# A change to a kernel

A Trainium2 kernel in raw Bass. Each change is traced through the code before it is run; then its result is given, and at the end why.

## The inputs

From the reference program:

~~~python
D_MODEL = 1024
BATCH = 1
SEQ = 256
DEPTH = 2
GRID_W = 64
CTX_LEN = 256
EPS = 1e-6
NEG_INF = -1e30
NA_HEADS = 8
NA_HEAD_DIM = 64
NA_WIDTH = NA_HEADS * NA_HEAD_DIM
NA_KH = 8
NA_KW = 16
SGU_GROUPS = 8
SGU_WIDTH = D_MODEL - NA_WIDTH
SGU_GROUP_DIM = SGU_WIDTH // SGU_GROUPS
SGU_CHUNK = 128
HYB_IN = 3 * NA_WIDTH + 2 * SGU_WIDTH
RET_HEADS = 8
RET_QK_DIM = D_MODEL // RET_HEADS
RET_V_DIM = 2 * RET_QK_DIM
RET_QK_WIDTH = RET_HEADS * RET_QK_DIM
RET_V_WIDTH = RET_HEADS * RET_V_DIM
RET_CHUNK = 128
RET_IN = 2 * RET_QK_WIDTH + 2 * RET_V_WIDTH
ROPE_BASE = 10000.0
D_FF = 2816
CONV_W = 3
N_EVEN = (DEPTH + 1) // 2
N_ODD = DEPTH // 2
N_META = 16
A_HEADS = 4
A_WIDTH = D_MODEL
A_HEAD_DIM = A_WIDTH // A_HEADS
A_CHUNK = 64
B_WIDTH = D_MODEL
B_BLOCKS = 8
B_BLOCK_DIM = B_WIDTH // B_BLOCKS
B_CONV = 4
LRU_C = 8.0
C_HEADS = D_MODEL // 128
C_QK_DIM = D_MODEL // (2 * C_HEADS)
C_V_DIM = 2 * C_QK_DIM
ROT_DIM = C_QK_DIM // 4
ROPE_THETA = 500000.0
Q_BLOCK = 128
def setup_inputs(seed=0):
    out = dict(first_inputs(seed))
    for name, value in second_inputs(seed + 1).items():
        if name != "x":
            out[name + "_2"] = value
    return out
def setup_inputs(seed=0):
    import zlib
    import numpy as np
    out = dict(_drawn_inputs(seed))
    spreads = {}
    factors = {'na_rpb': 21.572,
     'ffn_conv_b': 3.295,
     'lru_conv_b_2': 3.748,
     'lru_b_r_2': 64.0,
     'lru_b_i_2': 63.764,
     'c_lambda_2': 8.0,
     'c_subln_2': 3.688}
    for name, (base, spread) in spreads.items():
        noise = np.random.default_rng([zlib.crc32(name.encode()), seed]).standard_normal(out[name].shape)
        drawn = base * np.exp(spread * noise) if base else spread * noise
        out[name] = __import__('jax').numpy.asarray(drawn.astype(out[name].dtype))
    for name, factor in factors.items():
        out[name] = (out[name] * factor).astype(out[name].dtype)
    return out
~~~

## The kernel

This version passes the check below. Parts that the changes do not touch are left out, as marked.

~~~python
from contextlib import ExitStack
import math
import numpy as np
import concourse.bass as bass
from concourse import mybir
F32 = mybir.dt.float32
F32R = mybir.dt.float32r
ALU = mybir.AluOpType
ACT = mybir.ActivationFunctionType
AX = mybir.AxisListType
P = 128
D = 1024
DC = D // P
SEQ = 256
CTX = 256
META = 16
T1 = CTX + SEQ
T2 = META + SEQ
LAT = CTX
# ... lines 20 to 22 left out
FFH = 11
MLH = 16
# ... lines 25 to 29 left out
    at, n = {}, 0
# ... lines 31 to 36 left out
        at[name] = n
# ... lines 38 to 48 left out
PROJ = [
# ... lines 50 to 54 left out
    Proj("ffn0_in0", FFH, 8, 2, T1), Proj("ffn0_out0", 8, FFH, 1, T1),
    Proj("ffn0_in1", FFH, 8, 2, T1), Proj("ffn0_out1", 8, FFH, 1, T1),
    Proj("ret_k", 4, 8, 2, T1), Proj("ret_q", 4, 8, 2, SEQ), Proj("ret_v", 8, 8, 2, T1, kind="tok"),
    Proj("ret_g", 8, 8, 2, SEQ, kind="pair", freed_by="act"), Proj("ret_out", 8, 16, 1, SEQ),
    Proj("ffn1_in0", FFH, 8, 2, SEQ), Proj("ffn1_out0", 8, FFH, 1, SEQ),
    Proj("ffn1_in1", FFH, 8, 2, SEQ), Proj("ffn1_out1", 8, FFH, 1, SEQ),
# ... lines 61 to 63 left out
    Proj("mlp0_in0", 8, 8, 2, T2), Proj("mlp0_out0", 8, MLH, 1, T2),
    Proj("mlp0_in1", 8, 8, 2, T2), Proj("mlp0_out1", 8, MLH, 1, T2),
# ... lines 66 to 69 left out
    Proj("mlp1_in0", 8, 8, 2, SEQ), Proj("mlp1_out0", 8, MLH, 1, SEQ),
    Proj("mlp1_in1", 8, 8, 2, SEQ), Proj("mlp1_out1", 8, MLH, 1, SEQ),
# ... lines 72 to 74 left out
    half, before = {"act": 0, "dve": 0}, None
# ... lines 76 to 80 left out
        before = before if p.solo else None
# ... lines 82 to 118 left out
        with eng.Fori(0, pairs) as i:
            for b in range(2):
                body(Step(p, i, first + b))
    for s in range(first + 2 * pairs, p.n):
        body(Step(p, None, s))
def stack_kernel(nc, t, out, layers):
    proj = _number(layers)
    ctx = ExitStack()
    with ctx:
        base = 16512
        def at(name, shape, offset, dt=F32):
            assert offset + 4 * int(np.prod(shape[1:])) <= 229344 - base, name
            return nc.alloc_sbuf_tensor_at(name, shape, dt, offset=base + offset)
        KB = 1024
        w_raw = at("w_raw", [P, 2, SLOT], 0)
        w_hi = at("w_hi", [P, 2, SLOT], 16 * KB, F32R)
        w_lo = at("w_lo", [P, 2, SLOT], 32 * KB, F32R)
        X = at("X", [P, DC, T1], 48 * KB)
        HB = 4352 * 4
        h0 = 64 * KB
        c0 = h0 + 2 * HB
        at_const = [c0]
        def const(name, shape):
            t = at(name, shape, at_const[0])
            at_const[0] += (4 * int(np.prod(shape[1:])) + 31) // 32 * 32
            return t
        vec = const("vec", [P, NVEC])
        ident = const("ident", [P, P])
        ones = const("ones", [P, P])
        swap_ret = const("swap_ret", [P, P])
        swap_c = const("swap_c", [P, P])
        head_sel = const("head_sel", [P, 4, P])
        one_row = const("one_row", [P, T2])
        rope_ret = const("rope_ret", [P, 2, SEQ])
        cvec = at("cvec", [P, DC, 62], at_const[0])
        rope_c = const("rope_c", [P, 2, T2])
        dist = const("dist", [P, SEQ])
# ... lines 156 to 166 stand in the diff
        sq = at("sq", [P, 2, T1], nt0 + 2 * KB)
        root = at("root", [P, T1], nt0 + 6 * KB)
        rstd = at("rstd", [P, T1], nt0 + 8 * KB)
        nt = at("nt", [P, 2, T1], nt0 + 10 * KB)
        n32 = at("n32", [P, 2, T1], nt0 + 14 * KB)
# ... lines 172 to 178 stand in the diff
        rstd2 = at("rstd2", [P, T2], A + 92 * KB)
# ... lines 180 to 189 stand in the diff
        hid2 = at("hid2", [P, 2, 2, T2], A + 72 * KB)
        g_sb = at("g_sb", [P, 4, T1], A + 16 * KB)
        u_sb = at("u_sb", [P, 4, T1], A + 52 * KB)
        v_sb = at("v_sb", [P, 4, 512], A)
        k_sb = at("k_sb", [P, 4, T1], A + 24 * KB)
        q_sb = at("q_sb", [P, 4, T1], A + 32 * KB)
        rpb = at("rpb", [P, 8, 6, GRID_W], A + 40 * KB)
        sgu_w = at("sgu_w", [P, 8, P], A + 52 * KB)
        sgu_b = at("sgu_b", [P, 4, P], A + 56 * KB)
        gT = at("gT", [P, 4, 512], A + 62 * KB)
        sgu_x = at("sgu_x", [P, 512], A + 70 * KB)
        s_sb = at("s_sb", [P, 2, 2, T1], A + 8 * KB)
        pT = at("pT", [P, 2, 2, 4, SEQ], A + 60 * KB)
        SG_hi, SG_lo = at("SGhi", [P, 4, T1], A + 16 * KB, F32R), at("SGlo", [P, 4, T1], A + 52 * KB, F32R)
# ... lines 204 to 220 stand in the diff
        og = at("og", [P, 8, T2], A + 26 * KB)
        xb = at("xb", [P, 8, T2], A + 35 * KB)
        gate = at("gate", [P, 8, T2], A + 44 * KB)
        vT = at("vT", [P, 3, D], A + 53 * KB)
        l_t1 = at("l_t1", [P, 2, T2], A + 78 * KB - 256)
        IF = at("IF", [P, 12, T2], A + 65 * KB)
        c_mask = at("c_mask", [P, 2, T2], A + 80 * KB)
        lru_w = at("lru_w", [P, 2, 8, P], A + 84 * KB)
        m0, m1 = h0 + 8 * 4 * T2, h0 + HB + 8 * 4 * T2
        m_Dk = at("m_Dk", [P, 3, T2], m0)
        m_P = at("m_P", [P, 3, T2], m0 + 12 * T2)
        m_E = at("m_E", [P, T2], m0 + 24 * T2)
        m_ad = at("m_ad", [P, T2], m0 + 28 * T2)
        m_h = at("m_h", [P, 2, T2], m1)
        m_sqr = at("m_sqr", [P, 2, T2], m1 + 8 * T2)
        m_rt = at("m_rt", [P, 2, T2], m1 + 16 * T2)
        l_e2 = at("l_e2", [P, 2, T2], m1 + 24 * T2)
        cq = at("cq", [P, 8, T2], A)
        ck = at("ck", [P, 8, T2], A + 9 * KB)
        cvF = at("cvF", [P, 8, T2], A + 18 * KB)
        cvT = at("cvT", [P, 3, D], A + 27 * KB)
        c_sb = at("c_sb", [P, 3, 2, T2], A + 39 * KB)
        cP = at("cP", [P, 2, 3, SEQ], A + 46 * KB)
        c_rope = at("c_rope", [P, 2, 2, T2], A + 53 * KB)
        co = at("co", [P, 4, SEQ], A + 58 * KB)
        csq = at("csq", [P, 2, SEQ], A + 62 * KB)
        crt = at("crt", [P, 4, SEQ], A + 64 * KB)
        c_table = at("c_table", [P, 2, T2], A + 69 * KB)
        wk = ctx.enter_context(nc.psum_tensor("wk", [P, 4, 512], F32))
        acc = ctx.enter_context(nc.psum_tensor("acc", [P, 4, 512], F32))
        sems = {}
        def sem(name):
            sems[name] = ctx.enter_context(nc.semaphore(name))
            return sems[name]
        w_loaded = [sem("w_loaded0"), sem("w_loaded1")]
        hi_done, lo_done = sem("w_hi_done"), sem("w_lo_done")
        acc_ready = sem("acc_ready")
# ... lines 258 to 296 left out
        def split_hi(act, st, halves=(0, 1)):
# ... lines 298 to 304 left out
            for i, (a, b) in enumerate(((0, q.cut), (q.cut, q.width))):
                if i in halves:
                    act.activation(w_hi[:, r, a:b], w_raw[:, r, a:b], ACT.Copy).then_inc(hi_done, 1)
# ... lines 308 to 317 left out
        def split_first(eng):
            q = layers[0]
            for i, (a, b) in enumerate(((0, q.cut), (q.cut, q.width))):
                if eng is nc.scalar:
                    eng.wait_ge(w_loaded[0], 16)
                    eng.activation(w_hi[:, 0, a:b], w_raw[:, 0, a:b], ACT.Copy).then_inc(hi_done, 1)
# ... lines 324 to 335 left out
        def project(pe, name, x_hi, x_lo, need=None, after=None, fill=None, ks=None):
            p = proj[name]
            if fill and not after:
                after = lambda s: None
            def slot(st):
                r = st.parity()
                if p.solo:
                    pass
                elif st.i is not None or st.s >= 2:
                    pe.wait_ge(freed[p.freed_by], p.freed0 + st.s - 1)
                elif p.bank_of[st.s]:
                    pe.wait_ge(freed[p.bank_of[st.s][0]], p.bank_of[st.s][1])
                order = [(c, k) for c in range(p.tiles) for k in range(p.K)]
                first = need is not None and st.i is None and st.b == 0
                last = p.K - 1
                if first:
                    order.sort(key=lambda ck: (ks or range(p.K)).index(ck[1]))
                    last = order[-1][1]
                for j, (c, k) in enumerate(order):
                    o = acc_tile(p, r, c)
                    if p.solo and k == 0 and c % (p.tiles // 2) == 0:
                        solo_bank(pe, p, st.s, c // (p.tiles // 2))
                    if c == 0:
                        if k in (0, p.half):
                            pe.wait_ge(lo_done, 2 * st.s + (2 * p.slot0 + (1 if k == 0 else 2)))
                        if first:
                            need(k)
                    if p.kind == "tok":
                        w = slice(k * 256, k * 256 + 256)
                        toks = slice(P * c, P * c + P)
                        pe.matmul(o, x_hi(k)[:, toks], w_hi[:, r, w], start=k == 0, stop=False)
                        pe.matmul(o, x_hi(k)[:, toks], w_lo[:, r, w], start=False, stop=False)
                        mm = pe.matmul(o, x_lo(k)[:, toks], w_hi[:, r, w], start=False, stop=k == last)
                    else:
                        w = slice((k * p.C + c) * P, (k * p.C + c + 1) * P)
                        pe.matmul(o, w_hi[:, r, w], x_hi(k), start=k == 0, stop=False)
                        pe.matmul(o, w_hi[:, r, w], x_lo(k), start=False, stop=False)
                        mm = pe.matmul(o, w_lo[:, r, w], x_hi(k), start=False, stop=k == last)
                    if k == last:
                        mm.then_inc(acc_ready, 1)
                    if fill:
                        fill(st.s, j)
            each_slot(pe, p, slot, peel=True, after=after)
# ... lines 379 to 438 left out
        def act_ada_pair(act, i):
# ... lines 440 to 442 left out
            act.activation(ada_rows[0][:, i % 2, :], wk[:, 1 + i % 2, 0:256], ACT.Copy).then_inc(ada_staged, 1)
        def act_ada(act, first, last):
            for s in range(first, last):
                n, a, b, _ = ada_group(s - ADA_FIRST)
                act.wait_ge(ada_used, s + 1)
                if s - ADA_FIRST == b - 1:
                    if n >= 1:
                        act.wait_ge(ada_done, ADA_PAIRS + n)
                    act.activation(ada_rows[1][:, 0, :], wk[:, 2, 0:256], ACT.Copy).then_inc(ada_staged, 1)
# ... lines 452 to 454 left out
        def pe_ada_first(pe):
            pe.wait_ge(s_cvec, 1)
            for i in range(ADA_PAIRS):
# ... lines 458 to 465 left out
                for c in range(2):
                    o = wk[:, 3, 0:32].rearrange("p (j x) -> p j x", j=2)[:, :, 4 * i + 2 * c:4 * i + 2 * c + 2]
                    mm = pe.matmul(o, ada_rows[0][:, i % 2, c * P:(c + 1) * P],
# ... lines 469 to 478 left out
        def pe_ada_close(pe, g):
# ... lines 480 to 483 left out
            for c in range(2):
                o = wk[:, 3, x:x + 4 * w].rearrange("p (j x) -> p j x", x=4)[:, :, 2 * c:2 * c + 2]
                mm = pe.matmul(o, ada_rows[1][:, 0, c * P:(c + 1) * P], V("pad", 0, 2 * w).rearrange("p (j s) -> p j s", s=2),
# ... lines 487 to 502 left out
        def dve_plain(dve, name, after=None):
# ... lines 504 to 548 left out
        NORMS = [(T1, 0, BOTH, ada_gain(0, 0), ada_shift(0, 0)), (T1, 0, BOTH, ada_gain(0, 2), ada_shift(0, 3)),
                 (T1, 0, BOTH, ada_gain(1, 0), ada_shift(1, 0)), (SEQ, LAT, ONLY, ada_gain(1, 2), ada_shift(1, 3))]
# ... lines 551 to 555 left out
        n32_ready, hhi_ready, h_ready = sem("norm_out_ready"), sem("h_hi_ready"), sem("h_ready")
# ... lines 557 to 571 left out
                    return
                p = proj[("ab_out1", "mlp0_out1", None, "mlp1_out1")[j - 5]]
                eng.wait_ge(freed["dve"], p.freed0 + c // p.C + 1)
            if j == 4:
                eng.wait_ge(s_meta, 5 * 16)
        def squares_of(j):
            return (sq4, None, root4) if j == 4 else (sq2, sq2_acc, root2)
        def pe_norm(pe, j, between=None):
            n = NORMS[j][0]
            for c in range(DC):
                pe.wait_ge(nsq_ready, DC * j + c + 1)
                pe.matmul(wk[:, 0, 0:n], ones[:, :], sq[:, c % 2, 0:n], start=c == 0, stop=c == DC - 1)\
                    .then_inc(nsq_used, 1)
                if between:
                    between(c)
        def act_norm(act, j, meanwhile=None, between=None):
            n, x0, groups, gain, shift = NORMS[j]
            if j == 0:
                act.wait_ge(s_vec, 16)
            for c in range(DC):
                x_ready_for(act, j, c)
                if c >= 2:
                    act.wait_ge(nsq_used, DC * j + c - 1)
                act.activation(sq[:, c % 2, 0:n], X[:, c, x0:x0 + n], ACT.Square).then_inc(nsq_ready, 1)
                if between:
                    between(c)
            act.wait_ge(nsq_used, DC * (j + 1))
            act.activation(root[:, 0:n], wk[:, 0, 0:n], ACT.Sqrt, bias=V("eps"), scale=1.0 / D).then_inc(root_ready, 1)
            if meanwhile:
                meanwhile()
            act.wait_ge(s_gain, (4, 6, 8, 9)[j])
            for c in range(DC):
                act.wait_ge(nt_ready, DC * j + c + 1)
                if c >= 2:
                    act.wait_ge(h_ready, DC * j + c - 1)
                for i, (s, a, b) in enumerate(groups):
                    kw = {} if shift is None else {"bias": shift(s, c)}
# ... lines 609 to 615 stand in the diff
            dve.reciprocal(rstd[:, 0:n], root[:, 0:n]).then_inc(rstd_ready, 1)
            if meanwhile:
                meanwhile()
# ... lines 619 to 625 stand in the diff
                    dve.wait_ge(n32_ready, DC * j + c - 1)
                dve.tensor_tensor(nt[:, c % 2, 0:n], X[:, c, x0:x0 + n], rstd[:, 0:n], ALU.mult).then_inc(nt_ready, 1)
                if c >= 1:
                    lo(c - 1)
            lo(DC - 1)
        WIDTH = {4: T2, 5: T2, 6: T2, 7: SEQ, FINAL: SEQ}
        def act_scaled(act, j, c):
            sq2, sq2_acc, root2 = squares_of(j)
            x_ready_for(act, j, c)
            act.wait_ge(nsq_used, DC * j + c - 1 if c >= 2 else DC * j)
            if j == FINAL:
                x = X[:, c, CTX:T1]
                act.activation(sq2[:, c % 2, 0:SEQ], x, ACT.Square).then_inc(nsq_ready, 1)
                act.activation(last[:, c, :], x, ACT.Identity, scale=NORMS[j][3](0, c)).then_inc(hhi_ready, 1)
                return
            n = WIDTH[j]
            x = X[:, c, T1 - n:T1]
            act.activation(sq2[:, c % 2, 0:n], x, ACT.Square).then_inc(nsq_ready, 1)
            act.activation(H_hi[T2][:, c, 0:n], x, ACT.Identity, scale=NORMS[j][3](0, c)).then_inc(hhi_ready, 1)
        def dve_scaled(dve, j, c):
            n = WIDTH[j]
            dve.wait_ge(hhi_ready, DC * j + c + 1)
            dve.scalar_tensor_tensor(H_lo[T2][:, c, 0:n], X[:, c, T1 - n:T1], NORMS[j][3](0, c),
                                     H_hi[T2][:, c, 0:n].bitcast(F32), ALU.mult, ALU.subtract).then_inc(h_ready, 1)
        def pool_square_sum(pool, j):
            sq2, sq2_acc, root2 = squares_of(j)
            n = WIDTH[j]
            for c in range(1, DC - 2):
                pool.wait_ge(nsq_ready, DC * j + c + 1)
                if c > 1:
                    pool.wait_ge(nsq_used, DC * j + c)
                pool.tensor_tensor(sq2_acc[:, 0:n], sq2[:, 0, 0:n] if c == 1 else sq2_acc[:, 0:n], sq2[:, c % 2, 0:n], ALU.add)\
                    .then_inc(nsq_used, 2 if c == 1 else 1)
        def pe_square_chunk(pe, j, c):
            sq2, sq2_acc, root2 = squares_of(j)
            n = WIDTH[j]
            pe.wait_ge(nsq_ready, DC * j + c + 1)
# ... lines 663 to 682 left out
        def final_norm(eng, by_pool):
            eng.wait_ge(rstd_ready, FINAL + 1)
            for c in range(DC):
                if (c in BY_POOL) == by_pool:
                    eng.wait_ge(hhi_ready, DC * FINAL + c + 1)
# ... lines 688 to 694 left out
        def act_first_norm(act):
            def hi(i):
                act.wait_ge(s_gain, i + 1)
                for c in (2 * i, 2 * i + 1):
# ... lines 699 to 702 left out
                    act.activation(n32[:, c % 2, a:b], nt[:, c % 2, a:b], ACT.Identity, scale=ada_gain(0, 0)(s, c),
                                   bias=ada_shift(0, 0)(s, c)).then_inc(n32_ctx, 1)
                for c in (2 * i, 2 * i + 1):
                    act.wait_ge(n32_ctx, c + 1)
                    act.wait_ge(n32_ready, c + 1)
                    act.activation(H_hi[T1][:, c, :], n32[:, c % 2, :], ACT.Copy).then_inc(hhi_ready, 1)
# ... lines 709 to 718 left out
            hi(0)
            act_ada_pair(act, 2)
            hi(1)
            split_first(act)
            act_ada_pair(act, 3)
            hi(2)
            hi(3)
        def dve_first_norm(dve):
# ... lines 727 to 741 left out
            for i in range(4):
                dve_mod_first(dve, i)
                dve.wait_ge(s_gain, i + 1)
                for c in (2 * i, 2 * i + 1):
                    dve.wait_ge(nt_ready, c + 1)
                    if c >= 2:
                        dve.wait_ge(hhi_ready, c - 1)
                    s, a, b = BOTH[1]
                    dve.tensor_scalar(n32[:, c % 2, a:b], nt[:, c % 2, a:b], ada_gain(0, 0)(s, c), ada_shift(0, 0)(s, c),
# ... lines 751 to 755 left out
                for c in (2 * i, 2 * i + 1):
                    dve.wait_ge(hhi_ready, c + 1)
                    dve.tensor_tensor(H_lo[T1][:, c, :], n32[:, c % 2, :], H_hi[T1][:, c, :].bitcast(F32),
# ... lines 759 to 761 left out
        def h_need(pe, j):
            return lambda k: pe.wait_ge(h_ready, DC * j + k + 1)
        RES = [(T1, 0, BOTH, (0, 1), "hyb_out"), (T1, 0, BOTH, (0, 3), "ffn0_out1"),
               (SEQ, LAT, ONLY, (1, 1), "ret_out"), (SEQ, LAT, ONLY, (1, 3), "ffn1_out1")]
# ... lines 766 to 849 left out
        def act_ffn_in(act, layer, half, after=None):
            p = proj[ffn_name(layer, half, "in")]
            n, f0 = p.T, (2 * layer + half) * FFH
            def slot(st):
                split_hi(act, st)
                f, r = st.s + f0, st.parity()
                for c in range(2):
# ... lines 857 to 859 left out
                    m = st.s + (22 * c + FFH * half)
# ... lines 861 to 866 left out
        def dve_ffn_in(dve, layer, half):
            p = proj[ffn_name(layer, half, "in")]
            n, f0 = p.T, (2 * layer + half) * FFH
            def seqs(ap, a, b):
                return ap.rearrange("p (q t) -> p q t", t=SEQ)[:, :, a:b]
            def slot(st):
                split_lo(dve, st)
                f, r = st.s + f0, st.parity()
                for c in range(2):
                    dve.wait_ge(conv_mid, 2 * f + c + 1)
                    o = cgu[:, r, c, 0:n]
                    w = Vd("conv_w", st.s + (22 * c + FFH * half + layer * 3 * 44))
                    dve.scalar_tensor_tensor(seqs(o, 1, SEQ), seqs(acc_tile(p, r, c), 0, SEQ - 1), w, seqs(o, 1, SEQ),
                                             ALU.mult, ALU.add).then_inc(conv_left, 1)
                for c in range(2):
                    dve.wait_ge(conv_left, 2 * f + c + 1)
                    o = cgu[:, r, c, 0:n]
                    w = Vd("conv_w", st.s + (22 * c + FFH * half + (layer * 3 + 2) * 44))
# ... lines 885 to 887 left out
        def pool_hidden(pool, p, f0, left, right, ready):
            n = p.T
            def slot(st):
                f, r = st.s + f0, st.parity()
                hi = F_hi[n][:, bass.ds(st.s, 1), :] if st.i is not None else F_hi[n][:, st.s, :]
                lo = F_lo[n][:, bass.ds(st.s, 1), :] if st.i is not None else F_lo[n][:, st.s, :]
                ready(st)
                pool.tensor_tensor(hid[:, r, 0:n], left(r), right(r), ALU.mult).then_inc(hid_mul, 1)
                pool.tensor_tensor(hi, left(r), right(r), ALU.mult).then_inc(hid_mul, 1)
                pool.wait_ge(hid_mul, 2 * f + 2)
                pool.tensor_tensor(lo, hid[:, r, 0:n], hi.bitcast(F32), ALU.subtract).then_inc(hid_done, 1)
            each_slot(pool, p, slot)
        def mid_count(half, st, c):
            return 4 * FFH + 3 * FFH * half + (3 * st + c if st else 1 + c)
        def act_ffn_in_alone(act, half):
            p = proj[ffn_name(1, half, "in")]
            n, f0 = p.T, (2 + half) * FFH
            def high(s):
                r = (p.slot0 + s) % 2
                act.wait_ge(hid_mul, 2 * FFH + f0 + s + 1)
                act.activation(F_hi[n][:, s, :], hid[:, r, 0:n], ACT.Copy).then_inc(conv_mid, 1)
            for s in range(p.n):
# ... lines 910 to 912 left out
                for c in range(2):
# ... lines 914 to 916 left out
                    m = s + (22 * c + FFH * half)
# ... lines 918 to 924 left out
        def dve_ffn_in_alone(dve, half):
            p = proj[ffn_name(1, half, "in")]
            n, f0 = p.T, (2 + half) * FFH
# ... lines 928 to 932 left out
            def low(s):
                r = (p.slot0 + s) % 2
                dve.wait_ge(conv_mid, mid_count(half, s + 1, 2) if s + 1 < p.n else 4 * FFH + 3 * FFH * (half + 1))
                dve.tensor_tensor(F_lo[n][:, s, :], hid[:, r, 0:n], F_hi[n][:, s, :].bitcast(F32), ALU.subtract).then_inc(hid_done, 1)
            for s in range(p.n):
# ... lines 938 to 942 left out
                for c in range(2):
                    dve.wait_ge(conv_mid, mid_count(half, s, c))
                    o = cgu[:, r, c, 0:n]
                    w = V("conv_w", s + (22 * c + FFH * half + 3 * 44))
                    dve.scalar_tensor_tensor(o[:, 1:SEQ], acc_tile(p, r, c)[:, 0:SEQ - 1], w, o[:, 1:SEQ],
                                             ALU.mult, ALU.add).then_inc(conv_left, 1)
                for c in range(2):
                    dve.wait_ge(conv_left, 2 * f + c + 1)
                    o = cgu[:, r, c, 0:n]
                    w = V("conv_w", s + (22 * c + FFH * half + 5 * 44))
# ... lines 953 to 958 left out
        def pool_ffn_in(pool, layer, half):
            p = proj[ffn_name(layer, half, "in")]
            f0 = (2 * layer + half) * FFH
# ... lines 962 to 965 left out
        def pe_ffn(pe, layer, half, j, after_in=None, after_out=None):
            n = proj[ffn_name(layer, half, "in")].T
            f0 = (2 * layer + half) * FFH
            project(pe, ffn_name(layer, half, "in"), lambda k: H_hi[n][:, k, :], lambda k: H_lo[n][:, k, :],
                    need=h_need(pe, j) if half == 0 else None, after=after_in)
            project(pe, ffn_name(layer, half, "out"), lambda k: F_hi[n][:, k, :], lambda k: F_lo[n][:, k, :],
                    need=lambda k: pe.wait_ge(hid_done, f0 + k + 1), after=after_out)
# ... lines 973 to 1003 left out
        def dve_copy_tokens(dve, name, dst, after=None):
# ... lines 1005 to 1014 left out
        def all_freed(eng, name):
            p = proj[name]
            eng.wait_ge(freed[p.freed_by], p.freed0 + p.n)
# ... lines 1018 to 1022 left out
        def pe_sgu_turn(pe, tt):
            if tt == 0:
                all_freed(pe, "hyb_g")
# ... lines 1026 to 1154 left out
        def pe_attn_scores(pe, i):
# ... lines 1156 to 1159 left out
            if tt == 0:
                all_freed(pe, f"hyb_qk{hp}")
# ... lines 1162 to 1175 left out
        def pe_attn_values(pe, g):
            hp, n = g // 2, keys_of(2 * g) // P
            all_freed(pe, f"hyb_v{g // 4}")
# ... lines 1179 to 1202 left out
        def act_attn_copy(act, i):
# ... lines 1204 to 1206 left out
            for hd in range(2):
                act.wait_ge(at_tr, 2 * i + hd + 1)
                act.activation(pT[:, g % 2, hd, 0:n, (i % 2) * P:(i % 2) * P + P],
                               wk[:, 2 * (i % 2) + hd, 0:n * P].rearrange("p (k q) -> p k q", q=P), ACT.Copy).then_inc(at_pt, 1)
        def act_attn_hi(act, g):
            act.wait_ge(at_o, g + 1)
            x = (g % 2) * CTX
            act.activation(AT_hi[:, g // 2, x:x + 256], acc[:, 2 + g % 2, 0:256], ACT.Copy).then_inc(at_hi, 1)
# ... lines 1215 to 1222 left out
        def act_hyb_rest(act):
# ... lines 1224 to 1227 left out
            for s in range(2):
                st = Step(p, None, s)
                split_hi(act, st)
                for c in range(2):
                    act_attn(act, 64 + 16 * s + 8 * c, 72 + 16 * s + 8 * c)
                    act.wait_ge(acc_ready, st.tile(c))
                    act.activation(u_sb[:, 2 * s + c, :], acc_tile(p, st.parity(), c), ACT.Copy)\
                        .then_inc(half_freed["act"] if c == 0 else freed["act"], 1)
        def act_hyb_tail(act):
            def gelu(c):
                if c == 0:
                    all_freed(act, "hyb_u")
                act.activation(u_sb[:, c, :], u_sb[:, c, :], ACT.Gelu_apprx_tanh).then_inc(sgu_gelu, 1)
            def hi(c):
                act.wait_ge(sgu_out, c + 1)
                act.activation(SG_hi[:, c, :], u_sb[:, c, :], ACT.Copy).then_inc(sgu_hi, 1)
            gelu(0)
            gelu(1)
            hi(0)
            gelu(2)
            hi(1)
            act_attn(act, 96, 102)
            gelu(3)
            hi(2)
            act_attn(act, 102, 110)
            hi(3)
# ... lines 1254 to 1311 left out
        def dve_hyb_tail(dve):
# ... lines 1313 to 1315 left out
            def lo(c):
# ... lines 1317 to 1321 left out
            lo(0)
            out(2)
            lo(1)
            out(3)
            lo(2)
            dve_attn(dve, 97, 110)
            lo(3)
# ... lines 1329 to 1354 left out
        def r_part(which, h, c):
            return rv_out[:, 2 * which + c, h * 256:h * 256 + 256]
        def rope_items():
            return [x for h in range(RH) for x in (rk[:, h, LAT:T1], rq[:, h, :])]
# ... lines 1359 to 1378 left out
        def pe_ret_scores(pe, h):
            if h == 0:
                all_freed(pe, "ret_v")
# ... lines 1382 to 1384 left out
            for kt in range(4):
                mm = pe.matmul(acc[:, 2 + kt // 2, (kt % 2) * 256:(kt % 2) * 256 + 256],
                               rk[:, h, kt * P:(kt + 1) * P], rq[:, h, :], start=True, stop=True)
            mm.then_inc(r_s, 1)
        def pe_ret_values(pe, h):
# ... lines 1390 to 1393 left out
            for c in range(2):
                for kt in range(4):
                    mm = pe.matmul(wk[:, h % 2, c * 256:(c + 1) * 256], rv[:, kt, h * 256 + c * P:h * 256 + (c + 1) * P],
                                   r_weights(h)[:, kt, :], start=kt == 0, stop=kt == 3)
            mm.then_inc(r_o, 1)
        def pe_ret_squares(pe, h):
# ... lines 1400 to 1402 left out
            for c in range(2):
                mm = pe.matmul(wk[:, 3, 0:256], ones[:, :], r_sq[:, c, :], start=c == 0, stop=c == 1)
# ... lines 1405 to 1412 left out
        def act_ret_decay(act, h):
# ... lines 1414 to 1421 left out
            d = r_dec[h % 2]
            act.activation(d[:, 0:2, :], r_ctx[:, :, :], ACT.Exp, scale=V("decay", h))
            act.activation(r_e[:, :, :], r_ctx[:, :, :], ACT.Exp, scale=tiny[:, NDEC + h:NDEC + h + 1],
# ... lines 1425 to 1427 left out
        def act_ret_square(act, h):
# ... lines 1429 to 1431 left out
            act.activation(r_sq[:, :, :], wk[:, h % 2, :].rearrange("p (c n) -> p c n", c=2), ACT.Square).then_inc(r_sqd, 1)
        def act_ret_root(act, h):
# ... lines 1434 to 1436 left out
            act.activation(r_rs[:, 0, :], wk[:, 3, 0:256], ACT.Sqrt, bias=V("eps"), scale=1.0 / 256).then_inc(r_root, 1)
        def act_ret_hi(act, h):
            act.wait_ge(r_mixed, 2 * h + 2)
            act.activation(rv_out[:, 0:2, h * 256:h * 256 + 256], ro[:, h, :, :], ACT.Copy).then_inc(r_hi, 1)
        def act_ret_g(act):
            p = proj["ret_g"]
            def slot(st):
# ... lines 1444 to 1454 left out
                act.activation(rg[:, 2 * h:2 * h + 2, :], acc[:, st.parity(), :].rearrange("p (c n) -> p c n", c=2),
# ... lines 1456 to 1462 left out
        def pool_ret(pool):
            for h in range(RH):
                d = r_dec[h % 2]
                pool.wait_ge(r_exp, h + 1)
                pool.tensor_tensor(d[:, 0:2, :], d[:, 0:2, :], r_e[:, :, :], ALU.add).then_inc(r_D, 1)
# ... lines 1468 to 1470 left out
        def dve_decays(dve):
# ... lines 1472 to 1474 left out
            for kt in range(2):
                dve.tensor_scalar(r_ctx[:, kt, :], dist[:, :], float(CTX - P * kt), None, ALU.add).then_inc(s_decay, 1)
                dve.tensor_scalar(r_dist[:, 0, kt, :], dist[:, :], float(-P * kt), 0.0, ALU.add, ALU.max).then_inc(s_dist, 1)
                dve.tensor_scalar(r_dist[:, 1, kt, :], dist[:, :], float(-P * kt), 0.0, ALU.add, ALU.min).then_inc(s_dist, 1)
        def dve_ret_arg(dve, h):
            d = r_dec[h % 2][:, 2:4, :]
            if h >= 2:
                dve.wait_ge(r_pt, h - 1)
            dve.tensor_scalar(d, r_dist[:, 0, :, :], V("decay", h), None, ALU.mult).then_inc(r_arg, 1)
            dve.wait_ge(r_arg, 2 * h + 1)
            dve.scalar_tensor_tensor(d, r_dist[:, 1, :, :], tiny[:, NDEC + h:NDEC + h + 1], d, ALU.mult, ALU.add)\
                .then_inc(r_arg, 1)
        def dve_ret_weights(dve, h):
# ... lines 1488 to 1491 left out
            dve.scalar_tensor_tensor(r_weights(h), acc[:, 2:4, :].rearrange("p b (k n) -> p (b k) n", k=2), P ** -0.5,
                                     r_dec[h % 2][:, :, :], ALU.mult, ALU.mult).then_inc(r_pt, 1)
        def dve_ret_normed(dve, h):
            dve.wait_ge(r_root, h + 1)
            dve.reciprocal(r_rs[:, 1, :], r_rs[:, 0, :]).then_inc(r_nrm, 1)
            dve.wait_ge(r_nrm, 3 * h + 1)
            for c in range(2):
                dve.tensor_tensor(ro[:, h, c, :], wk[:, h % 2, c * 256:c * 256 + 256], r_rs[:, 1, :], ALU.mult).then_inc(r_nrm, 1)
            dve.wait_ge(freed["act"], proj["ret_g"].freed0 + h + 1)
            for c in range(2):
                dve.wait_ge(r_nrm, 3 * h + 2 + c)
                dve.scalar_tensor_tensor(ro[:, h, c, :], ro[:, h, c, :], V("gn_g", 2 * h + c), rg[:, 2 * h + c, :],
                                         ALU.mult, ALU.mult).then_inc(r_mixed, 1)
        def dve_ret_lo(dve, h):
            dve.wait_ge(r_hi, h + 1)
            dve.tensor_tensor(rv_out[:, 2:4, h * 256:h * 256 + 256], ro[:, h, :, :],
                              rv_out[:, 0:2, h * 256:h * 256 + 256].bitcast(F32), ALU.subtract).then_inc(r_lo, 1)
# ... lines 1509 to 1516 left out
        def dve_ret_values(dve):
            p = proj["ret_v"]
            def slot(st):
# ... lines 1520 to 1529 left out
                for c in range(4):
                    ins = dve.tensor_scalar(rv[:, c, st.s * 256:st.s * 256 + 256], acc[:, b + c // 2, (c % 2) * 256:(c % 2) * 256 + 256],
                                            tiny[:, V_MEAN + c:V_MEAN + c + 1], None, ALU.add)
                ins.then_inc(freed["dve"], 1)
            each_slot(dve, p, slot, after=lambda s: dve_rope(dve, rope_items(), [2 * s, 2 * s + 1], SEQ, rope_ret, r_rope, 0))
        V_SUM, V_MEAN = 88, 92
        def act_mlp_in(act, layer, half):
            p = proj[f"mlp{layer}_in{half}"]
            g0 = (2 * layer + half) * p.n
            def squares(s):
# ... lines 1540 to 1545 left out
                act.activation(F_hi[T2][:, m:m + 2, 0:p.T], x, ACT.Square).then_inc(mh_mul, 1)
# ... lines 1547 to 1553 left out
        def dve_mlp_in(dve, layer, half):
            p = proj[f"mlp{layer}_in{half}"]
            g0 = (2 * layer + half) * p.n
            def low(s):
                r, m = (p.slot0 + s) % 2, 2 * s
                dve.wait_ge(mh_mul, 2 * (g0 + s + 1))
                for c in range(2):
                    dve.tensor_tensor(F_lo[T2][:, m + c, 0:p.T], hid2[:, r, c, 0:p.T], F_hi[T2][:, m + c, 0:p.T].bitcast(F32),
# ... lines 1562 to 1578 left out
        def dve_add(dve, name, after=None, meanwhile={}, scaled=None):
# ... lines 1580 to 1615 left out
        def pe_mlp(pe, layer, j):
            for half in range(2):
                g0 = (2 * layer + half) * MLH
                n = (T2, SEQ)[layer]
                project(pe, f"mlp{layer}_in{half}", lambda k: H_hi[T2][:, k, 0:n], lambda k: H_lo[T2][:, k, 0:n],
                        need=h_need(pe, j) if half == 0 else None, fill=square_sum_at(pe, j) if half == 0 else None)
                project(pe, f"mlp{layer}_out{half}", lambda k: F_hi[T2][:, k, 0:n], lambda k: F_lo[T2][:, k, 0:n],
                        need=lambda k: pe.wait_ge(mh_done, g0 + k + 1))
        def load_second(pool):
            pool.wait_ge(h_ready, 4 * DC)
            pool.dma_start(X[:, :, X2:LAT], t["meta"]).then_inc(s_meta, 16)
# ... lines 1627 to 1713 left out
        def act_turn_values(act, vT, g0, banks, turns, which=range(6)):
            for i in which:
                (t0, n), half = TILES2[i // 2], i % 2
                act.wait_ge(s_vt, g0 + i + 1)
                act.activation(vT[0:n, i // 2, half * 512:half * 512 + 512], banks[0:n, 4 - turns + i % turns, :],
                               ACT.Copy).then_inc(s_vtc, 1)
# ... lines 1720 to 1732 left out
        def pe_mlstm_scores(pe, h):
            if h == 0:
# ... lines 1735 to 1737 left out
                all_freed(pe, "ab_qk")
# ... lines 1739 to 1797 left out
        def act_mlstm_hi(act, h):
            act.wait_ge(m_out, 2 * h + 2)
            act.activation(AB_hi[:, 2 * h:2 * h + 2, :], m_h[:, :, :], ACT.Copy).then_inc(m_hi, 1)
# ... lines 1801 to 1945 left out
        def act_lru(act):
            def gelu():
                all_freed(act, "ab_gate")
# ... lines 1949 to 1952 left out
            for i in range(4):
                act.wait_ge(l_h, 3 * i + 3)
                act.activation(H_hi[T2][:, 8 + 2 * i:10 + 2 * i, :], XC[:, 2 * i:2 * i + 2, :], ACT.Copy).then_inc(l_hi, 1)
        def lru_conv(dve, j):
            if j == 0:
                all_freed(dve, "ab_xb")
# ... lines 1959 to 1982 left out
        def dve_lru(dve, link):
# ... lines 1984 to 1993 left out
            def low(i):
                dve.wait_ge(l_hi, i + 1)
                dve.tensor_tensor(H_lo[T2][:, 8 + 2 * i:10 + 2 * i, :], XC[:, 2 * i:2 * i + 2, :],
                                  H_hi[T2][:, 8 + 2 * i:10 + 2 * i, :].bitcast(F32), ALU.subtract).then_inc(l_lo, 1)
# ... lines 1998 to 2006 left out
        CU, C_FIRST, C_OUT = 2 * CH, 12, 12
# ... lines 2008 to 2024 left out
        def pe_c_rope(pe, i):
            p = proj[f"c_qk{i // 2}"]
            if i == 0:
                all_freed(pe, "mlp0_out1")
            if i % 2 == 0:
                pe.wait_ge(half_freed["act"], p.halves[0])
            else:
                all_freed(pe, p.name)
# ... lines 2033 to 2037 left out
        def pe_c_turn(pe, h):
# ... lines 2039 to 2042 left out
            else:
                all_freed(pe, p.name)
# ... lines 2045 to 2112 left out
        def pe_c_stage(pe, x_hi, x_lo):
            for s in range(C_OUT):
                project(pe, C_SLOTS[s], x_hi, x_lo, need=h_need(pe, 6) if s == 0 else None, fill=lambda _, j, s=s: pe_c(pe, s, j, 16))
            project(pe, "c_outa", lambda k: H_hi[T2][:, 8 + k, 0:SEQ], lambda k: H_lo[T2][:, 8 + k, 0:SEQ],
                    need=lambda k: pe.wait_ge(c_lo, k + 1), fill=lambda s, j: pe_c(pe, C_OUT + s, j, 8))
            all_freed(pe, "c_outa")
            pe.wait_ge(c_root, CH - 1)
            project(pe, "c_outb", lambda k: H_hi[T2][:, 12 + k, 0:SEQ], lambda k: H_lo[T2][:, 12 + k, 0:SEQ],
                    need=lambda k: pe.wait_ge(c_lo, k + 5))
        def act_c_evict(act, s, c):
# ... lines 2123 to 2125 left out
            ins = act.activation((ck if c else cq)[:, h, :], acc_tile(st.p, 0, c), ACT.Copy)
            ins.then_inc(freed["act"] if c else half_freed["act"], 1)
        def act_c_turned(act, h):
            act.wait_ge(s_vt, 6 + h + 1)
            act.activation(cvT[0:META, 0, h * P:(h + 1) * P], acc[0:META, 2, 0:P], ACT.Copy)
            act.activation(cvT[:, 1:3, h * P:(h + 1) * P], acc[:, 2, P:3 * P].rearrange("p (k n) -> p k n", k=2), ACT.Copy)\
# ... lines 2132 to 2142 left out
        def act_c_copy(act, w):
# ... lines 2144 to 2148 left out
            act.activation(cP[0:META, h % 2, 0, a:b], wk[0:META, 2, 0:P], ACT.Copy)
            act.activation(cP[:, h % 2, 1:2 + qt, a:b], wk[:, 2, P:(2 + qt) * P].rearrange("p (k n) -> p k n", n=P), ACT.Copy)\
                .then_inc(c_pt, 1)
        def act_c_square(act, h):
# ... lines 2153 to 2157 left out
            act.activation(co[:, h % 4, :], V_BANK[h % 2][:, 0:SEQ], ACT.Copy).then_inc(c_sq, 1)
# ... lines 2159 to 2164 left out
        def act_c_hi(act, h):
            act.wait_ge(c_fin, 2 * h + 2)
            act.activation(H_hi[T2][:, 8 + h, 0:SEQ], co[:, h % 4, :], ACT.Copy).then_inc(c_hi, 1)
# ... lines 2168 to 2280 left out
        def dve_c_lo(dve, h):
            dve.wait_ge(c_hi, h + 1)
            dve.tensor_tensor(H_lo[T2][:, 8 + h, 0:SEQ], co[:, h % 4, :], H_hi[T2][:, 8 + h, 0:SEQ].bitcast(F32),
# ... lines 2284 to 2403 left out
        def store_out(sp):
            mine = 0
            for c in [c for c in range(DC) if c not in BY_POOL] + list(BY_POOL):
                if c in BY_POOL:
                    sp.wait_ge(mh_done, 4 * MLH + BY_POOL.index(c) + 1)
# ... lines 2409 to 2422 left out
        def _(act):
# ... lines 2424 to 2440 left out
            act_plain(act, "ret_k")
            act_plain(act, "ret_q")
            act_ret_decay(act, 0)
            act_plain(act, "ret_v")
# ... lines 2445 to 2466 left out
        def _(dve):
# ... lines 2468 to 2480 left out
            dve_copy(dve, "ret_k", rk)
            dve_copy(dve, "ret_q", rq)
# ... lines 2483 to 2518 left out
            pool_ret(pool)
            pool_y_sum(pool, 2)
            load_second(pool)
            pool_ffn(pool, 1, 3)
            pool_mlstm(pool)
            pool_square_sum(pool, 5)
            pool_square_sum(pool, 6)
            pool_square_sum(pool, 7)
            pool_square_sum(pool, FINAL)
            final_norm(pool, True)
        @block.tensor
        def _(pe):
            pe_first_norm(pe)
            pe_ada_first(pe)
            hyb = (lambda k: H_hi[T1][:, k, :], lambda k: H_lo[T1][:, k, :])
            project(pe, "hyb_g", *hyb, need=h_need(pe, 0))
            project(pe, "hyb_qk0", *hyb, fill=lambda s, j: pe_sgu(pe, j))
            project(pe, "hyb_v0", *hyb, fill=lambda s, j: pe_sgu(pe, 16 + j // 2) if j % 2 else None)
            project(pe, "hyb_qk1", *hyb, fill=lambda s, j: pe_attn(pe, j))
            project(pe, "hyb_qk2", *hyb, fill=lambda s, j: pe_attn(pe, 16 + j))
            project(pe, "hyb_v1", *hyb, fill=lambda s, j: pe_attn(pe, 32 + j // 2) if j % 2 else None)
            project(pe, "hyb_qk3", *hyb, fill=lambda s, j: pe_attn(pe, 48 + j))
            project(pe, "hyb_u", *hyb, fill=lambda s, j: pe_attn(pe, 64 + 16 * s + j))
            all_freed(pe, "hyb_u")
            project(pe, "hyb_out", lambda k: AT_hi[:, k, :] if k < 4 else SG_hi[:, k - 4, :],
                    lambda k: AT_lo[:, k, :] if k < 4 else SG_lo[:, k - 4, :], need=hyb_need(pe),
                    ks=(0, 1, 2, 4, 5, 6, 7, 3), fill=lambda s, j: pe_hyb_out(pe, s, j))
            for g in (0, 1):
                pe_ada(pe, ADA_OUT + g)
            pe_residual(pe, 0)
            for g in (2, 3):
                pe_ada(pe, ADA_OUT + g)
            pe_norm(pe, 1, between=lambda c: pe_ada(pe, ADA_OUT + 4 + c // 2) if c in (1, 3, 5) else None)
            for g in (7, 8):
                pe_ada(pe, ADA_OUT + g)
            pe_ffn_halves(pe, 0, 1)
            pe_norm(pe, 2, between=lambda c: pe_ada(pe, ADA_LATE + 4 + c // 2) if c in (1, 3, 5) else None)
# ... lines 2556 to 2562 stand in the diff
            project(pe, "ret_v", *hyb, after=lambda s: (all_freed(pe, "ret_q") if s == 0 else None,
                                                        pe_rope(pe, rope_items(), [2 * s, 2 * s + 1], SEQ, swap_ret, 0)))
            project(pe, "ret_g", *ret, fill=lambda s, j: pe_ret(pe, s, j))
            pe_ret_squares(pe, RH - 1)
            all_freed(pe, "ret_g")
            project(pe, "ret_out", lambda k: r_part(0, k // 2, k % 2), lambda k: r_part(1, k // 2, k % 2),
                    need=lambda k: pe.wait_ge(r_lo, k // 2 + 1))
            pe_residual(pe, 2)
            pe_norm(pe, 3)
            pe_ffn_halves(pe, 1, 3)
            second = (lambda k: H_hi[T2][:, k, :], lambda k: H_lo[T2][:, k, :])
            project(pe, "ab_if", *second, need=h_need(pe, 4), fill=lambda s, j: pe_square_chunk(pe, 4, j // 2) if j % 2 else None)
            project(pe, "ab_qk", *second)
            project(pe, "ab_v", *second)
            project(pe, "ab_xb", *second, after=lambda s: (pe_gate_columns(pe) if s == 0 else None,
                                                          all_freed(pe, "ab_v") if s == 0 else None,
                                                          pe_turn_values(pe, vF, 0, wk, 2, TURNS[s])))
            project(pe, "ab_o", *second, fill=lambda s, j: pe_mlstm(pe, s, j))
            project(pe, "ab_gate", *second, fill=lambda s, j: pe_mlstm(pe, 4 + s, j), after=lambda s: pe_lru(pe) if s == 0 else None)
            project(pe, "ab_out0", lambda k: AB_hi[:, k, :], lambda k: AB_lo[:, k, :],
                    need=lambda k: pe.wait_ge(m_lo, k // 2 + 1))
            project(pe, "ab_out1", lambda k: H_hi[T2][:, 8 + k, :], lambda k: H_lo[T2][:, 8 + k, :],
                    need=lambda k: pe.wait_ge(l_lo, k // 2 + 1))
            pe_mlp(pe, 0, 5)
            pe_c_stage(pe, *second)
            pe_mlp(pe, 1, 7)
            pe_square_sum(pe, FINAL)
def _slots(w, cols=256):
    rows, m = w.shape
    return np.ascontiguousarray(w.reshape(rows // P, P, m // cols, cols).transpose(2, 1, 0, 3)
                                .reshape(m // cols, P, rows // P * cols))
def _chunks(v):
    return np.ascontiguousarray(v.reshape(-1, P).T)
def _packed(a):
    cols = np.zeros((P, NVEC), np.float32)
    def put(name, block):
        cols[:block.shape[0], VEC[name]:VEC[name] + block.shape[1]] = block
    both = np.stack([a["c"][0], a["c_ctx"]])
    put("c", both.reshape(2, DC, P).transpose(2, 1, 0).reshape(P, 2 * DC))
    for name, v in [("norm_g", a["norm_g"]), ("ada_b", a["ada_b"]), ("conv_w", a["ffn_conv_w"]), ("conv_b", a["ffn_conv_b"]),
                    ("gn_g", a["ret_gn_g"]), ("norm_mix", a["norm_mix_2"]), ("norm_mlp", a["norm_mlp_2"]),
                    ("norm_final", a["norm_final_2"]), ("mlstm_norm", a["mlstm_norm_2"]), ("lru_conv_w", a["lru_conv_w_2"]),
# ... lines 2605 to 2644 left out
def _weights(a):
# ... lines 2646 to 2654 left out
    hyb = a["hyb_w_in"][0]
    for hp in range(4):
        w[f"hyb_qk{hp}"] = _slots(np.concatenate([hyb[:, x + hp * P:x + (hp + 1) * P] for x in (0, 512)], 1))
    for i in range(2):
        w[f"hyb_v{i}"] = _slots(hyb[:, 1024 + 256 * i:1280 + 256 * i])
    w["hyb_u"], w["hyb_g"] = _slots(hyb[:, 1536:2048]), _slots(hyb[:, 2048:2560])
    w["hyb_out"] = _slots(a["hyb_w_out"][0])
    ret = a["ret_w_in"][0]
    for name, x, y in [("q", 0, 1024), ("k", 1024, 2048), ("v", 2048, 4096), ("g", 4096, 6144)]:
        w["ret_" + name] = _slots(ret[:, x:y])
# ... lines 2665 to 2692 left out
    at = np.arange(8)[None, None, :, None, None] * 465 + rows * 31 + cols
# ... lines 2694 to 2706 left out
~~~

## The check

Each version is built for the chip and then run in the instruction-level simulator with its race detector on. The run must end, and the outputs must be finite and agree with the reference within bounds. A version can fail by a data race, a semaphore race, a deadlock, NaN or inf, wrong values, a read of memory that it has not written, or a refusal by the build. The simulator fills memory that was never written with NaN and refuses most reads of bytes that still belong to an earlier tile. The race detector takes semaphore waits and drains, with what follows from them, as order. Queue order serves between TensorE's matmuls and transposes, except in the row-tile case below; on another engine it does not order a compute instruction's write after an earlier compute instruction's read, whatever the distance. It also counts as data races, when nothing orders them, two engines on one PSUM bank and 32-partition quadrant, reads included; two matmuls from different row tiles of one tiling mode into one bank and quadrant; and two Pool instructions in which different Q7 cores both read or both write the same 16 partitions, the cores being counted from each operand's start partition. A wait on an engine's compute instruction covers its earlier compute instructions. Most reads of SBUF or PSUM bytes last written under another tensor's name are refused, padding included.

## Change 1, to the kernel above

~~~diff
--- before.py
+++ after.py
@@ -156,11 +156,12 @@
         mod = const("mod", [P, 2, 48, 2])
         gains = const("gains", [P, 2, 4, 2, DC])
         tiny = const("tiny", [P, 96])
-        A = at_const[0]
-        H_hi = {T1: at("Hhi512", [P, DC, T1], h0, F32R), SEQ: at("Hhi256", [P, 16, SEQ], h0, F32R),
+        A = (at_const[0] + 255) // 256 * 256
+        H_hi = {T1: at("Hhi512", [P, DC, T1], h0, F32R), SEQ: at("Hhi256", [P, DC, SEQ], h0 + 64, F32R),
                 T2: at("Hhi272", [P, 16, T2], h0, F32R)}
-        H_lo = {T1: at("Hlo512", [P, DC, T1], h0 + HB, F32R), SEQ: at("Hlo256", [P, 16, SEQ], h0 + HB, F32R),
+        H_lo = {T1: at("Hlo512", [P, DC, T1], h0 + HB + 256 + 0, F32R), SEQ: at("Hlo256", [P, DC, SEQ], h0 + HB + 256 + 64, F32R),
                 T2: at("Hlo272", [P, 16, T2], h0 + HB, F32R)}
+        R_hi, R_lo = at("Rhi", [P, DC, T1], h0 + 64, F32R), at("Rlo", [P, DC, T1], h0 + HB + 256 + 64, F32R)
         Y = at("Y", [P, DC, T1], A)
         nt0 = A + 60 * KB - 256
         sq_acc = at("sq_acc", [P, T1], nt0 + 12 * KB)
@@ -172,7 +173,7 @@
         ada_first = [at(f"ada_first{i}", [P, SLOT], o) for i, o in enumerate(
             (nt0 + 18 * KB, A + 50 * KB, A, A + 8 * KB, A + 16 * KB, A + 24 * KB, A + 34 * KB, A + 42 * KB))]
         ada_ring = at("ada_ring", [P, 2, SLOT], nt0 + 18 * KB)
-        ada_rows = [at("ada_rows0", [P, 2, 256], A + 32 * KB), at("ada_rows1", [P, 1, 256], h0 + 16 * KB)]
+        ada_rows = [at("ada_rows0", [P, 2, 256], A + 32 * KB), at("ada_rows1", [P, 1, 256], h0 + 16 * KB + 128)]
         sq2 = at("sq2", [P, 2, T2], A + 85 * KB)
         sq2_acc = at("sq2_acc", [P, T2], A + 88 * KB)
         root2 = at("root2", [P, T2], A + 90 * KB)
@@ -180,10 +181,10 @@
         sq4 = at("sq4", [P, 2, T2], A + 53 * KB)
         root4 = at("root4", [P, T2], A + 58 * KB)
         last = at("last", [P, DC, SEQ], h0)
-        F_hi = {T1: at("Fhi512", [P, FFH, T1], A + 16 * KB, F32R), SEQ: at("Fhi256", [P, FFH, SEQ], A + 16 * KB, F32R),
-                T2: at("Fhi272", [P, MLH, T2], A + 16 * KB, F32R)}
-        F_lo = {T1: at("Flo512", [P, FFH, T1], A + 38 * KB, F32R), SEQ: at("Flo256", [P, FFH, SEQ], A + 38 * KB, F32R),
-                T2: at("Flo272", [P, MLH, T2], A + 38 * KB, F32R)}
+        F_hi = {T1: at("Fhi512", [P, FFH, T1], A + 16 * KB, F32R), SEQ: at("Fhi256", [P, FFH, SEQ], A + 16 * KB + 64, F32R),
+                T2: at("Fhi272", [P, MLH, 288], A + 16 * KB + 64, F32R)}
+        F_lo = {T1: at("Flo512", [P, FFH, T1], A + 38 * KB, F32R), SEQ: at("Flo256", [P, FFH, SEQ], A + 38 * KB + 64, F32R),
+                T2: at("Flo272", [P, MLH, 288], A + 38 * KB + 64, F32R)}
         cgu = at("cgu", [P, 2, 2, T1], A + 60 * KB)
         sg = at("sg", [P, 2, T1], A + 68 * KB)
         hid = at("hid", [P, 2, T1], A + 72 * KB)
@@ -204,17 +205,17 @@
         AT_hi, AT_lo = at("AThi", [P, 4, T1], A + 32 * KB, F32R), at("ATlo", [P, 4, T1], A + 24 * KB, F32R)
         rk = at("rk", [P, 8, T1], A)
         ro = at("ro", [P, 8, 2, SEQ], A)
-        rv = at("rv", [P, 4, 2048], A + 16 * KB)
-        rv_out = at("rv_out", [P, 4, 2048], A + 16 * KB, F32R)
-        r_ctx = at("r_ctx", [P, 2, SEQ], A + 88 * KB)
-        rq = at("rq", [P, 8, SEQ], A + 48 * KB)
-        rg = at("rg", [P, 16, SEQ], A + 56 * KB)
-        r_dist = at("r_dist", [P, 2, 2, SEQ], A + 72 * KB)
-        r_dec = [at(f"r_dec{i}", [P, 4, SEQ], A + (76 + 4 * i) * KB) for i in range(2)]
-        r_rope = at("r_rope", [P, 2, 2, SEQ], A + 80 * KB)
-        r_e = at("r_e", [P, 2, SEQ], A + 84 * KB)
-        r_rs = at("r_rs", [P, 2, SEQ], A + 86 * KB)
-        r_sq = at("r_sq", [P, 2, SEQ], A + 90 * KB)
+        rv = at("rv", [P, 4, 2048], A + 16 * KB + 64)
+        rv_out = at("rv_out", [P, 4, 2048], A + 16 * KB + 64, F32R)
+        r_ctx = at("r_ctx", [P, 2, SEQ], A + 88 * KB + 64)
+        rq = at("rq", [P, 8, SEQ], A + 48 * KB + 64)
+        rg = at("rg", [P, 16, SEQ], A + 56 * KB + 64)
+        r_dist = at("r_dist", [P, 2, 2, SEQ], A + 72 * KB + 64)
+        r_dec = [at(f"r_dec{i}", [P, 4, SEQ], A + (76 + 4 * i) * KB + 64) for i in range(2)]
+        r_rope = at("r_rope", [P, 2, 2, SEQ], A + 80 * KB + 64)
+        r_e = at("r_e", [P, 2, SEQ], A + 84 * KB + 64)
+        r_rs = at("r_rs", [P, 2, SEQ], A + 86 * KB + 64)
+        r_sq = at("r_sq", [P, 2, SEQ], A + 90 * KB + 64)
         qk = at("qk", [P, 16, T2], A)
         AB_hi, AB_lo = at("ABhi", [P, 8, T2], A, F32R), at("ABlo", [P, 8, T2], A + 8 * 4 * T2, F32R)
         vF = at("vF", [P, 8, T2], A + 17 * KB)
@@ -609,7 +610,8 @@
                     ins = act.activation(n32[:, c % 2, a:b], nt[:, c % 2, a:b], ACT.Identity, scale=gain(s, c), **kw)
                 ins.then_inc(n32_ready, 1)
                 act.wait_ge(n32_ready, DC * j + c + 1)
-                act.activation(H_hi[n][:, c, 0:n], n32[:, c % 2, 0:n], ACT.Copy).then_inc(hhi_ready, 1)
+                hi = R_hi if j == 2 else H_hi[n]
+                act.activation(hi[:, c, 0:n], n32[:, c % 2, 0:n], ACT.Copy).then_inc(hhi_ready, 1)
         def dve_norm(dve, j, meanwhile=None):
             n, x0, groups, gain, shift = NORMS[j]
             dve.wait_ge(root_ready, j + 1)
@@ -619,7 +621,8 @@
             dve.wait_ge(rstd_ready, j + 1)
             def lo(c):
                 dve.wait_ge(hhi_ready, DC * j + c + 1)
-                dve.tensor_tensor(H_lo[n][:, c, 0:n], n32[:, c % 2, 0:n], H_hi[n][:, c, 0:n].bitcast(F32),
+                hi, lo = (R_hi, R_lo) if j == 2 else (H_hi[n], H_lo[n])
+                dve.tensor_tensor(lo[:, c, 0:n], n32[:, c % 2, 0:n], hi[:, c, 0:n].bitcast(F32),
                                   ALU.subtract).then_inc(h_ready, 1)
             for c in range(DC):
                 if c >= 2:
@@ -2556,7 +2559,7 @@
             for g in (7, 8):
                 pe_ada(pe, ADA_LATE + g)
             pe_ada_close(pe, ADA_RING)
-            ret = (lambda k: H_hi[T1][:, k, LAT:T1], lambda k: H_lo[T1][:, k, LAT:T1])
+            ret = (lambda k: R_hi[:, k, LAT:T1], lambda k: R_lo[:, k, LAT:T1])
             project(pe, "ret_k", *hyb, need=h_need(pe, 2))
             pe.wait_ge(s_mod, 9)
             project(pe, "ret_q", *ret)
~~~

### Trace

1. The hunks, in order.
   - Constants hunk: `A` is rounded up to 256. `Hhi256`/`Hlo256` shrink from 16 to DC=8 chunks and move by 64 bytes. `Hlo512` moves by 256. New `Rhi` sits at h0+64 and new `Rlo` at h0+HB+256+64, both [P, 8, 512] F32R.
   - `ada_rows1` goes to h0+16 KB+128.
   - `Fhi256`/`Flo256` move by 64. `Fhi272`/`Flo272` move by 64 and get 288 columns per row.
   - The retention tensors `rv`, `rv_out`, `r_ctx`, `rq`, `rg`, `r_dist`, `r_dec`, `r_rope`, `r_e`, `r_rs`, `r_sq` move by 64. `rk` and `ro` stay.
   - `act_norm`: for j == 2 the high part goes to `R_hi`. `dve_norm`: for j == 2 the low part goes to `R_lo`.
   - Tensor queue: the `ret` lambdas read `R_hi`/`R_lo`. `project(pe, "ret_k", *hyb, ...)` is a context line.
   - No semaphore, PSUM bank or increment changes.

2. Layout of the H region, in bytes from h0. HB = 4352*4 = 17408 and c0 = 34816. `Hhi512` covers 0..16384 and `Rhi` covers 64..16448. `ada_rows1` covers 16512..17536. `Hlo512` starts at 17408+256 = 17664 and ends at 34048. `Rlo` covers 17728..34112. Does anything in the high or low set of one phase cross into a live neighbour? 16448 < 16512, 17536 < 17664 and 34112 < 34816, so `ada_rows1` is clear of both sets and the constants at c0 are untouched. Closed by these offsets.

3. `Hhi256` covers 64..8256 and `Hlo256` covers 17728..25920. Is any chunk above 7 of these still used? The printed users are `act_norm`/`dve_norm` at n = SEQ with c in range(DC), and `pe_ffn` with n = SEQ and K = 8 for `ffn1_in`. Chunks 8 to 15 are indexed in `H_hi[T2]`, by the LRU and c code, which keeps 16 chunks. The shrink closes on `Proj("ffn1_in0", FFH, 8, 2, SEQ)`.

4. F buffers. `Fhi272` takes 16*288*4 = 18432 bytes from A+16448 to A+34880. `Flo272` starts at A+38976 and ends at A+57408, below `hid2` at A+73728. The accesses slice columns, as in `F_hi[T2][:, k, 0:n]` and `F_hi[T2][:, m:m + 2, 0:p.T]`, so the 16 pad columns are not read by those lines. `Fhi256` is 11264 bytes, A+16448 to A+27712, and `Flo256` is A+38976 to A+50240, below `sq4` at A+54272. Both close.

5. Retention tensors. `rk` ends at A+16384 and `rv` starts at A+16448. `rv` is 32768 bytes, ending at A+49216, exactly where `rq` (48 KB + 64) begins. `rq` ends at A+57408, where `rg` begins. `rg` ends at A+73792, where `r_dist` begins. `r_dist` ends at A+77888, where `r_dec0` begins. `r_sq` ends at A+92 KB+64, which newly overlaps 64 bytes of `rstd2` at A+92 KB. `rstd2` serves the second layer set; its ordering lines are left out, so no finding rests on it. `r_dec1` and `r_rope` still share a start, as before. The waits that follow the `dve_decays` call are left out.

6. Who writes the normed input of layer 1? In `act_norm(j=2)`, `hi = R_hi if j == 2 else H_hi[n]` is followed by `act.activation(hi[:, c, 0:n], ...)` with n = T1 = 512. For c = 0 the bytes written are 64..2112 from h0, under the name `Rhi`. For c = 3 they are 6208..8256, and for c = 7 they are 14400..16448. `dve_norm` does the same with `Rlo` from 17728 on, reading `hi[:, c, 0:n].bitcast(F32)` from `Rhi`. The inner name `lo` shadows the function only inside itself, and the outer calls `lo(c - 1)` still reach the function. No writer of `Hhi512` or `Hlo512` appears for j = 2.

7. Who reads it? `ret_q` and `ret_g` take `*ret`, now `R_hi[:, k, LAT:T1]` and `R_lo[:, k, LAT:T1]`: same names as the writes, in bounds, closed. `ret_k` takes `*hyb`, and `ret_v` takes `*hyb` too. Is `hyb` rebound to R somewhere before `ret_k`? The only binding is at the top of the tensor block: `hyb = (lambda k: H_hi[T1][:, k, :], lambda k: H_lo[T1][:, k, :])`. From there to `ret_k` the tensor block is printed throughout, counting the lines in the diff, and none rebinds it. `H_hi` itself is a dict whose T1 entry remains `Hhi512`.

8. The first matmuls of `ret_k`, slot 0, k = 0, c = 0. `need(0)` waits `h_ready >= DC*2+0+1 = 17`. That count is reached by `dve_norm(j=2)` writing `Rlo` chunk 0, after `hhi_ready >= 17`, so `Rhi` chunk 0 has landed. The matmul `pe.matmul(o, w_hi[:, r, w], x_hi(k), start=k == 0, stop=False)` reads `Hhi512` bytes 0..2048. Bytes 0..64 keep the previous norm's data under `Hhi512`. Bytes 64..2048 were last written as `Rhi`. The check refuses most reads of bytes last written under another tensor's name, this matmul's among them, so this read is refused.

9. Could a race come before that refusal? Reading chunk k under the old name covers bytes 2048k to 2048k+2048, which meet only R chunks k-1 and k; both are covered by `h_ready >= 16+k+1`. For k = 7 the count is 24, all eight chunks. The read is ordered, merely of the wrong tensor. On the write side, `Rhi` chunk c overlaps `Hhi512` chunk c+1 by 64 bytes. The last readers of `Hhi512` are the `ffn0_in1` matmuls, and `pe_norm(2)` follows them on the same queue. `act_norm` waits `nsq_used >= DC*(j+1) = 24` before the root, so the first `Rhi` write follows the completion of those norm matmuls. A wait on an engine's compute instruction covers its earlier compute instructions, and the Trainium skill's TensorE page states that matmuls complete in program order. That suspicion closes.

10. Were the read not refused, the values would still be wrong: element t of chunk k in `Hhi512` holds R's element t-16, since 64 bytes are 16 fp32 values. Keys and values would be shifted by 16 tokens, with 16 stale or neighbouring-chunk tokens. `ret_v` at `x_hi(k)[:, toks]` has the same fault, later in the run.

11. Rounding `A` grows space by at most 255 bytes, and `at` asserts the limit by name. The constants' sizes are partly left out, so the total cannot be formed, and no build fault is shown.

12. Weighing: the certain fault on every schedule is `ret_k` reading `Hhi512` after norm 2 wrote the region as `Rhi`, met at its first high-part matmul. The `ret_v` read comes later, and the wrong values would appear only if the refusal were absent. The forecast is a refused read of bytes belonging to another tensor.

Verdict before the run: it reads memory that it has not written, or goes out of bounds (chance of passing: 3 in 100).

### Result

The version read memory that it had not written, or went out of bounds.

~~~text
RuntimeError: Attempt to read data for sbuf tensor Hhi512_67 (id: 24) accessed memory that's potentially conflicting with
  - Rhi_73 (line 131, 
~~~

## Trying a fix

Step 8 found it. The message's read tensor, `Hhi512_67` (id 24), is `ret_k`'s operand through `*hyb`; the conflicting owner, `Rhi_73`, is norm 2's output. The message is cut after "line 131,". Both `ret_k` and `ret_v` need full-width R operands.

~~~diff
--- before.py
+++ after.py
@@ -2561,8 +2561,9 @@
             pe_ada_close(pe, ADA_RING)
             ret = (lambda k: R_hi[:, k, LAT:T1], lambda k: R_lo[:, k, LAT:T1])
-            project(pe, "ret_k", *hyb, need=h_need(pe, 2))
+            tok = (lambda k: R_hi[:, k, :], lambda k: R_lo[:, k, :])
+            project(pe, "ret_k", *tok, need=h_need(pe, 2))
             pe.wait_ge(s_mod, 9)
             project(pe, "ret_q", *ret)
-            project(pe, "ret_v", *hyb, after=lambda s: (all_freed(pe, "ret_q") if s == 0 else None,
+            project(pe, "ret_v", *tok, after=lambda s: (all_freed(pe, "ret_q") if s == 0 else None,
                                                         pe_rope(pe, rope_items(), [2 * s, 2 * s + 1], SEQ, swap_ret, 0)))
             project(pe, "ret_g", *ret, fill=lambda s, j: pe_ret(pe, s, j))
~~~

All four retention input projections now read the tensors that norm 2 writes, at 512 or 256 tokens as before, and `h_need(pe, 2)` still covers each chunk. No semaphore count, allocation or space total changes. The remaining risk is a second fault hidden behind the refusal, such as a left-out reader of the old names or an ordering at the 64 bytes shared by `r_sq` and `rstd2`; the printed lines show none, so passing is likely. Chance of passing: 90 in 100.

The patched version passed the check.

The pass shows that, with the four retention input projections reading the R tensors, the check finds no other fault, with the left-out lines included; the patched version was not run on a chip. The patch cures the fault, also by address, since chunk k is read where norm 2 wrote it. It adds no wait and gives up no part of the change. The `ret_k` and `ret_v` edits were tested only together, so neither is proven alone.

## Why change 1 failed

The check's stated rule decides: it refuses most reads of bytes last written under another tensor's name, this matmul's among them. Before the change, norm 2 wrote `H_hi[T1]` and `H_lo[T1]` and the same `*hyb` lines read them, so name and address agreed.

A chip knows no names, but by the code's addresses it would read each chunk 64 bytes, or 16 fp32 tokens, too low, so keys and values would be wrong; not run.

The trace in hindsight. The forecast was right. Steps 7 and 8 decided it, and both hold. One detail in step 1 is false: `Hlo256` moves by 320 bytes, from h0+HB to h0+HB+256+64, not by 64; step 3 uses the right offset, 17728, so nothing rests on the slip. The `rstd2` overlap in step 5 and the space total in step 11 rested on left-out lines; the patched version keeps both layouts and passes, which settles them for the check. The `ret_v` fault in step 10 is real by the code, and the patched version removes it with `*tok`.

To carry over. When a change sends a producer's output to a new tensor or a new address, follow every consumer of the old one, including those reached through a shared lambda pair such as `hyb` bound far above. Updating one pair (`ret`) does not update the other.
